# A change to a kernel

A Trainium2 kernel in Tile. Each change is traced through the code before it is run; then its result is given, and at the end why.

## The inputs

From the reference program:

~~~python
D_MODEL = 2048
BATCH = 1
SEQ = 512
DEPTH = 1
PLE_DIM = 256
RMS_EPS = 1e-6
N_HEADS = 16
QK_NOPE_DIM = 128
QK_ROPE_DIM = 64
V_HEAD_DIM = 128
QK_HEAD_DIM = QK_NOPE_DIM + QK_ROPE_DIM
Q_LORA_RANK = 768
KV_LORA_RANK = 512
ROPE_THETA = 10000.0
Q_BLOCK = 128
D_RNN = D_MODEL
RNN_BLOCKS = 16
RNN_BLOCK_DIM = D_RNN // RNN_BLOCKS
CONV_WIDTH = 4
LRU_C = 8.0
PEER_HEADS = 8
N_KEYS = 128
N_EXPERTS = N_KEYS * N_KEYS
PEER_QUERY_DIM = 256
PEER_HALF = PEER_QUERY_DIM // 2
PEER_TOPK = 16
PEER_CHUNK = 128
IN_SPLITS = (Q_LORA_RANK, KV_LORA_RANK, QK_ROPE_DIM, D_RNN, D_RNN, D_MODEL, D_MODEL)
IN_WIDTH = Q_LORA_RANK + KV_LORA_RANK + QK_ROPE_DIM + 2 * D_RNN + 2 * D_MODEL
kernel_name = 'hybrid_mla_rglru_peer_block'
~~~

The reference program's inputs, by name, type and shape:

~~~text
x: float32 [1, 512, 2048]
p: float32 [1, 1, 512, 256]
attn_norm: float32 [1, 2048]
w_in: float32 [1, 2048, 9536]
b_gate: float32 [1, 4096]
q_norm: float32 [1, 768]
w_uq: float32 [1, 768, 3072]
kv_norm: float32 [1, 512]
w_ukv: float32 [1, 512, 4096]
w_attn_o: float32 [1, 2048, 2048]
conv_w: float32 [1, 4, 2048]
conv_b: float32 [1, 2048]
w_rg_a: float32 [1, 16, 128, 128]
b_rg_a: float32 [1, 16, 128]
w_rg_x: float32 [1, 16, 128, 128]
b_rg_x: float32 [1, 16, 128]
lru_lambda: float32 [1, 2048]
w_rnn_o: float32 [1, 2048, 2048]
w_out: float32 [1, 2048, 2048]
ffn_norm: float32 [1, 2048]
w_peer_q: float32 [1, 2048, 2048]
peer_subkeys: float32 [1, 8, 2, 128, 128]
peer_u: float32 [1, 16384, 2048]
peer_v: float32 [1, 16384, 2048]
ple_norm: float32 [1, 2048]
w_ple_gate: float32 [1, 2048, 2048]
w_ple_proj: float32 [1, 256, 2048]
final_norm: float32 [2048]
~~~

## The kernel

This version passes the check below. Parts that the changes do not touch are left out, as marked.

~~~python
from collections import deque
import numpy as np
import concourse.bass as bass
from concourse import mybir
F32 = mybir.dt.float32
F32R = mybir.dt.float32r
I32 = mybir.dt.int32
U32 = mybir.dt.uint32
BF16 = mybir.dt.bfloat16
AF = mybir.ActivationFunctionType
OP = mybir.AluOpType
AX = mybir.AxisListType
PSUM = bass.MemoryType.PSUM
DRAM = bass.MemoryType.DRAM
T = 512
D = 2048
NB = 4
KD = D // 128
H = 16
EPS = 1e-6
NEG = -1.0e30
EX = 32
NR = 128 // EX
T0 = 128 + EX
TD = T - T0
EG = 8
NG = 128 // EG
NC = 2048 // EG // 128
TG = 32
NI = 64
GS = 32
YS = -1
HT = 256
NROW = 3
BG_Q = 8.5
BG_U = (5.2, 3.2, 4.2)
BG_V = 3.2
BG_E = (1.2, 2.0)
_COLS = {}
_off = 0
for _n, _k in (("attn_norm", 16), ("b_gate", 32), ("q_norm", 6), ("kv_norm", 4), ("conv_w", 64), ("conv_b", 16),
               ("b_rg_a", 16), ("b_rg_x", 16), ("lru_lambda", 16), ("ffn_norm", 16), ("ple_norm", 16),
               ("final_norm", 16)):
    _COLS[_n] = (_off, _k)
    _off += _k
NVEC = _off
def body(tc, A, dbg=None):
    nc = tc.nc
    with (
        tc.tile_pool(name="const", bufs=1) as cp,
        tc.tile_pool(name="gran", bufs=16) as gp,
        tc.tile_pool(name="wts", bufs=2) as wp,
        tc.tile_pool(name="work", bufs=2) as kp,
        tc.tile_pool(name="psum", bufs=2, space=PSUM) as pp,
        tc.tile_pool(name="scratch", bufs=1, space=DRAM) as dp,
        tc.manual_schedule(),
    ):
        Block(tc, A, dbg, cp, gp, wp, kp, pp, dp).run()
class Block:
    def __init__(self, tc, A, dbg, cp, gp, wp, kp, pp, dp):
        self.tc, self.nc, self.A, self.dbg = tc, tc.nc, A, dbg
        self.cp, self.gp, self.wp, self.kp, self.pp, self.dp = cp, gp, wp, kp, pp, dp
        self.bg = deque()
        self.late = deque()
        self.credit = 0.0
        self.attn = deque()
        self.steps = 0.0
        self.later = []
    def gran(self, name, shape=(128, 4, T), dt=F32):
        return self.gp.tile(list(shape), dt, name=name, tag="g8")
    def work(self, name, shape=(128, T), dt=F32):
        return self.kp.tile(list(shape), dt, name=name, tag="w2", bufs=13)
    def small(self, name, shape, dt=F32, bufs=1):
        return self.kp.tile(list(shape), dt, name=name, tag=name, bufs=bufs)
    def const(self, name, shape, dt=F32):
        return self.cp.tile(list(shape), dt, name=name)
    def bank(self, name):
        return self.pp.tile([128, T], F32, name=name, tag=name, bufs={"acc": 3, "sc": 2, "tr": 2, "sm": 1}[name])
    def dram(self, name, shape):
        return self.dp.tile(list(shape), F32, name=name)
    def dump(self, name, ap):
        if self.dbg is not None and name in self.dbg:
            self.nc.sync.dma_start(self.dbg[name], ap)
    def col(self, name, k):
        return self.vec[:, _COLS[name][0] + k:_COLS[name][0] + k + 1]
    def split(self, hi, lo, src):
        self.nc.scalar.activation(hi, src, AF.Copy)
        self.nc.vector.tensor_tensor(lo, src, hi.bitcast(F32), OP.subtract)
    def split_gain(self, hi, lo, src, g):
        self.nc.scalar.activation(hi, src, AF.Copy, scale=g)
        self.nc.vector.scalar_tensor_tensor(lo, src, g, hi.bitcast(F32), op0=OP.mult, op1=OP.subtract)
    def mm3(self, ps, pairs):
        for o, a, b, st, sp in mm_list(ps, pairs):
            self.nc.tensor.matmul(o, a, b, start=st, stop=sp)
    def square_sum(self, acc, src, first, eng=None):
        nc = self.nc
        if first:
            nc.scalar.activation(acc, src, AF.Square)
        else:
            sq = self.work("sq")
            nc.scalar.activation(sq, src, AF.Square)
            (eng or nc.vector).tensor_tensor(acc, acc, sq, OP.add)
    def rstd(self, out, acc, dim, nb=NB):
        nc = self.nc
        ps = self.bank("sm")
        accs = acc if isinstance(acc, list) else [acc]
        for tb in range(nb):
            for i, a in enumerate(accs):
                nc.tensor.matmul(ps[:, tb:tb + 1], a[:, tb * 128:(tb + 1) * 128], self.ones[:, 0:1], start=i == 0,
                                 stop=i == len(accs) - 1)
        v = self.small("rv", (128, NB))[:, :nb]
        nc.vector.tensor_scalar(v, ps[:, 0:nb], 1.0 / dim, EPS, OP.mult, OP.add)
        r = self.small("rr", (128, NB))[:, :nb]
        nc.gpsimd.tensor_tensor(r, v, self.mhalf[:, :nb], OP.pow)
        yield 1.0
        dg = self.work("diag", (128, nb, 128))
        for tb in range(nb):
            nc.vector.tensor_scalar(dg[:, tb], self.ident, r[:, tb:tb + 1], None, op0=OP.mult)
        yield 1.0
        ps = self.bank("sm")
        for tb in range(nb):
            nc.tensor.matmul(ps[:, tb * 128:(tb + 1) * 128], self.ones, dg[:, tb], start=True, stop=True)
        R = self.work("R", (128, nb * 128))
        nc.scalar.activation(R, ps[:, :nb * 128], AF.Copy)
        out.append(R)
        yield 1.0
    def background(self, us):
        self.credit = min(self.credit + us, 4.0) if self.bg or self.late else 0.0
        while (self.bg or self.late) and self.credit > 0.0:
            queue = self.bg or self.late
            try:
                self.credit -= next(queue[0])
            except StopIteration:
                queue.popleft()
    def drain(self, flush=True):
        if self.dbg is not None:
            print("drain", [getattr(b, "__name__", b) for b in self.bg], len(self.later))
        while self.bg or self.late or (flush and self.later):
            if flush:
                due, self.later = self.later, []
                for x in due:
                    x[1]()
            self.credit = 0.0
            self.background(4.0)
    def defer(self, quarters, fn):
        self.later.append([quarters, fn])
    def quarter(self, us, rate):
        self.background(us)
        self.steps = self.steps + rate if self.attn else 0.0
        while self.attn and self.steps >= 1.0:
            self.steps -= 1.0
            for h in list(self.attn)[:2]:
                if h[0] == 0 and h is not self.attn[0] and self.attn[0][0] < 6:
                    break
                h[0] += 1
# ... lines 156 to 163 left out
    def load(self, un):
        n = un.get("n", 2048)
        if un.get("ahead"):
            un["raw"] = self.gran("wraw", (128, 2048))
        else:
            un["raw"] = self.wp.tile([128, 2048], F32, name="wraw", tag="wraw")[:, :n]
        self.nc.sync.dma_start(un["raw"], un["w"])
    def split_hi(self, un):
        n = un.get("n", 2048)
        un["hi"] = self.wp.tile([128, 2048], F32R, name="whi", tag="whi")[:, :n]
        un["lo"] = self.wp.tile([128, 2048], F32R, name="wlo", tag="wlo")[:, :n]
        self.nc.scalar.activation(un["hi"], un["raw"], AF.Copy)
    def split_lo(self, un):
        n = un.get("n", 2048)
        c = int(n * un.get("pool", 0.3))
        for eng, x in ((self.nc.gpsimd, slice(0, c)), (self.nc.vector, slice(c, n))):
            if x.stop > x.start:
                eng.tensor_tensor(un["lo"][:, x], un["raw"][:, x], un["hi"][:, x].bitcast(F32), OP.subtract)
    def run_units(self, units):
        nc = self.nc
        n, asked = len(units), 2
        for u, un in enumerate(units):
            if u > 0 and "post" in units[u - 1]:
                units[u - 1]["post"]()
            if "start" in un:
                un["start"]()
            while asked < n and asked <= u + 2 + units[asked].get("ahead", 0) and not un.get("late"):
                self.load(units[asked])
                asked += 1
            parts = un["mms"](un["hi"], un["lo"])
            for s in range(4):
                for o, a, b, st, sp in parts[s]:
# ... lines 196 to 201 left out
                if s == 2 and un.get("late"):
                    self.load(units[asked])
                    asked += 1
                if "step" in un:
                    un["step"](s)
                self.quarter(un.get("bg", 6.0) / 4.0, un.get("rate", 1.0))
        if "post" in units[-1]:
            units[-1]["post"]()
    def proj_unit(self, w, src, post, K=KD, n=T, bank="acc", **kw):
        hold = {}
        def mms(hi, lo):
            ps = hold["ps"] = self.bank(bank)
            wk = kcols(hi, lo, K)
            return chunks(mm_list(ps[:, :n], [(wk[k], src(k)) for k in range(K)]))
        return dict(w=w, mms=mms, post=lambda: post(hold["ps"]), **kw)
    def run(self):
        nc, A = self.nc, self.A
# ... lines 219 to 242 left out
        self.split_lo(units[0])
        units[1]["pool"] = 0
        self.zh, self.zl = [], []
        accs = [self.work("ssum"), self.work("ssum")]
        for g in range(4):
# ... lines 248 to 254 left out
            for x in {0: (0,), 1: (), 2: (1,), 3: (2, 3)}[g]:
                for j in range(4):
# ... lines 257 to 261 left out
                    else:
                        nc.scalar.activation(sq, xg[x][:, j], AF.Square)
                    if not new:
                        eng.tensor_tensor(acc, acc, sq, OP.add)
        nc.vector.tensor_copy(self.ident_r, itmp)
# ... lines 267 to 278 left out
        self.defer(7, first)
        self.defer(14, lambda: self.bg.append(self.softplus()))
        self.run_units(units)
        for _ in self.final(0):
            pass
    def zsrc(self, k):
        return self.zh[k // 4][:, k % 4], self.zl[k // 4][:, k % 4]
# ... lines 286 to 309 left out
        nc, A = self.nc, self.A
# ... lines 311 to 322 left out
        def tables():
            self.rope_g = self.gran("rope_g", (128, 2, T))
            nc.sync.dma_start(self.rope_g[:, 0], A["rope_c"])
            nc.sync.dma_start(self.rope_g[:, 1], A["rope_s"])
            self.lat = [self.gran("lat", dt=F32R) for _ in range(5)]
# ... lines 328 to 331 left out
    def xr_unit(self, grp, g, j):
        nc, A = self.nc, self.A
        m = 4 * g + j
        def post(ps):
# ... lines 336 to 348 left out
            def gates():
                gl = self.work("ghl", (128, 2, 256), F32R)
                self.split(gl[:, 0], gl[:, 1], graw)
                self.defer(1, lambda: products(gl))
            def products(gl):
                for q, (dst, b) in enumerate((("rg", "b_rg_a"), ("ig", "b_rg_x"))):
                    pg = self.bank("tr")
                    qs = slice(q * 128, (q + 1) * 128)
                    self.mm3(pg, [((gl[:, 0, qs], gl[:, 1, qs]), (xh, xl))])
                    nc.scalar.activation(grp[dst][:, j], pg, AF.Sigmoid, bias=self.col(b, m))
                if j == 3:
                    self.defer(0, lambda: self.bg.append(self.recurrence(grp, g)))
            self.defer(1, gates)
        return self.proj_unit(A["w_in"][m], self.zsrc, post)
    def yr_unit(self, grp, g, j):
        nc, A = self.nc, self.A
        def post(ps):
            if j == 0:
                grp["yr"] = self.gran("yr")
            nc.vector.tensor_tensor(grp["yr"][:, j], ps, self.R[0], OP.mult)
            if j == 3:
                self.bg.append(self.branch(grp, g))
        return self.proj_unit(A["w_in"][16 + 4 * g + j], self.zsrc, post)
    def recurrence(self, grp, g):
# ... lines 373 to 393 left out
    def branch(self, grp, g):
        nc = self.nc
        xc, yr = grp["xc"], grp["yr"]
        for j in range(4):
            nc.scalar.activation(yr[:, j], yr[:, j], AF.Gelu_apprx_tanh)
        yield 3.5
        nc.vector.tensor_tensor(yr, xc, yr, OP.mult)
        self.dump("Y%d" % g, yr)
        self.defer(2, lambda: nc.sync.dma_start(self.y_d[g], yr))
        yield 2.2
    def lat_at(self, n):
        return self.lat[n // 4][:, n % 4]
    def lat_unit(self, off, m, K, base, gname, dim):
        nc, A = self.nc, self.A
        def post(ps):
            if m == 0:
                self.lraw = [self.gran("lraw") for _ in range((K + 3) // 4)]
                self.lsum = self.work("ssum")
            raw = self.lraw
            d = raw[m // 4][:, m % 4]
            nc.vector.tensor_tensor(d, ps, self.R[0], OP.mult)
            self.square_sum(self.lsum, d, m == 0)
            if m == K - 1:
                Rl = []
                self.bg.append(self.rstd(Rl, self.lsum, dim))
                self.bg.append(norm(raw, Rl))
        def norm(raw, Rl):
            for k in range(K):
                d = raw[k // 4][:, k % 4]
                nc.vector.tensor_tensor(d, d, Rl[0], OP.mult)
                self.split_gain(self.lat_at(off + k), self.lat_at(10 + off + k), d, self.col(gname, k))
                yield 1.3
# ... lines 426 to 431 left out
        def rest():
            nc.gpsimd.tensor_tensor(sw, sw, self.rope_g[:, 1], OP.mult)
            nc.vector.tensor_tensor(src, src, self.rope_g[:, 0], OP.mult)
            self.defer(0, lambda: rest2())
        def rest2():
            nc.vector.tensor_tensor(src, src, sw, OP.add)
            self.split(dst_h, dst_l, src)
        self.defer(1, rest)
    def kr_post(self, ps):
        self.kpe_h, self.kpe_l = self.work("kpe_h", dt=F32R), self.work("kpe_l", dt=F32R)
        t = self.work("t1")
        self.nc.vector.tensor_tensor(t, ps, self.R[0], OP.mult)
        self.defer(0, lambda: self.rope(self.kpe_h, self.kpe_l, t))
    def gate_post(self, m):
        nc = self.nc
        def post(ps):
            t = self.work("t1")
            nc.vector.tensor_tensor(t, ps, self.R[0], OP.mult)
            nc.scalar.activation(t, t, AF.Sigmoid, bias=self.col("b_gate", m))
            nc.scalar.dma_start(self.gates_d[m], t)
        return post
    def cq(self, k):
        return self.lat_at(k), self.lat_at(10 + k)
    def ckv(self, k):
        return self.lat_at(6 + k), self.lat_at(16 + k)
    def attention_units(self):
        units = []
        self.o_d = self.dram("o_d", (16, 128, T))
        for hp in range(8):
            pair = {}
            units += [self.unit_a(pair, hp), self.unit_b(pair, hp), self.unit_c(pair, hp)]
        return units
    def unit_a(self, pair, hp):
        nc = self.nc
        hold = {}
        def mms(hi, lo):
            hold["r"], hold["q"] = self.bank("acc"), self.bank("acc")
            w = kcols(hi, lo, 12)
            return chunks(mm_list(hold["r"], [(w[k], self.cq(k)) for k in range(6)])
                          + mm_list(hold["q"], [(w[6 + k], self.cq(k)) for k in range(6)]))
        def step(s):
            if s == 2:
                t = self.work("t1")
                nc.scalar.activation(t, hold["r"], AF.Copy)
                qr = pair["qr"] = self.gran("qr", (128, 2, T), F32R)
                self.rope(qr[:, 0], qr[:, 1], t)
        def post():
            qk = pair["qk0"] = self.gran("qk", (128, 4, T), F32R)
            self.split(qk[:, 0], qk[:, 1], hold["q"])
        return dict(w=self.A["w_uq"][hp][:, :1536], n=1536, mms=mms, post=post, step=step, rate=1.0)
    def unit_b(self, pair, hp):
        hold = {}
        def mms(hi, lo):
            w = kcols(hi, lo, 8)
            out = []
# ... lines 487 to 506 left out
        def v_split(th):
            vv = pair["vv"]
            ps = hold["v"][th].rearrange("p (b n) -> p b n", b=2)
            self.split(vv[:, 0, 2 * th:2 * th + 2], vv[:, 1, 2 * th:2 * th + 2], ps)
        def step(s):
            if s == 1:
                self.split(pair["qk0"][:, 2], pair["qk0"][:, 3], hold["k"][0])
            if s == 2:
                qk = pair["qk1"] = self.gran("qk", (128, 4, T), F32R)
                self.split(qk[:, 2], qk[:, 3], hold["k"][1])
            if s == 3:
                v_split(0)
        def post():
            v_split(1)
            self.attn.append([0, self.attend(pair, hp, 0)])
        return dict(w=self.A["w_ukv"][hp], mms=mms, post=post, step=step, rate=1.5)
    def unit_c(self, pair, hp):
        def post(ps):
            self.split(pair["qk1"][:, 0], pair["qk1"][:, 1], ps)
            self.attn.append([0, self.attend(pair, hp, 1)])
        return self.proj_unit(self.A["w_uq"][hp][:, 1536:], self.cq, post, K=6, n=T, rate=0.5) | {"n": 768}
    def attend(self, pair, hp, j):
# ... lines 529 to 532 left out
        P = []
        pg = self.gran("pg", (128, 2048))
        def scores(i):
            n = (i + 1) * 128
            qs = slice(i * 128, n)
            ps = self.bank("sc")
            mms = []
            for a, b in ((0, 2), (0, 3), (1, 2)):
                mms.append((ps[:, :n], qk[:, a, qs], qk[:, b, :n]))
            for a, b in ((qr[hb, 0], self.kpe_h), (qr[hb, 0], self.kpe_l), (qr[hb, 1], self.kpe_h)):
                mms.append((ps[:, :n], a[:, qs], b[hb, :n]))
            mms.append((ps[:, qs], self.ident_b, self.mask_b))
            for z, (o, a, b) in enumerate(mms):
                nc.tensor.matmul(o, a, b, start=(z == 0), stop=(z == len(mms) - 1))
            mx = self.small("mx", (128, 1), bufs=4)
            nc.vector.tensor_reduce(mx, ps[:, :n], AX.X, OP.max)
# ... lines 549 to 553 left out
        def normed(i):
            pt, sm = P[i]
            nc.vector.reciprocal(sm, sm)
            nc.vector.tensor_scalar(pt, pt, sm, None, op0=OP.mult)
        def transposed(kb):
            ps = self.bank("tr")
            n = T - kb * 128
            for i in range(kb, NB):
                nc.tensor.transpose(ps[:, (i - kb) * 128:(i - kb + 1) * 128], P[i][0][:, kb * 128:(kb + 1) * 128],
                                    self.ident)
            ph, pl = self.work("th", dt=F32R), self.work("tl", dt=F32R)
            self.split(ph[:, :n], pl[:, :n], ps[:, :n])
            return ph[:, :n], pl[:, :n]
        def values(kb, pt):
            vh, vl = (vv[:, x, kb, j * 128:(j + 1) * 128] for x in range(2))
            for z, (a, b) in enumerate(((vh, pt[0]), (vh, pt[1]), (vl, pt[0]))):
                nc.tensor.matmul(po[:, kb * 128:], a, b, start=(kb == 0 and z == 0), stop=(kb == NB - 1 and z == 2))
# ... lines 571 to 603 left out
    def out_units(self, before):
        nc, A = self.nc, self.A
# ... lines 606 to 611 left out
        def pair_at(X, k):
            return X[0][k // 4][:, k % 4], X[1][k // 4][:, k % 4]
        def grow(X, k, name):
            if k % 4 == 0:
                X[0].append(self.gran(name, dt=F32R))
                X[1].append(self.gran(name, dt=F32R))
            return pair_at(X, k)
        def y_split():
            for k in range(KD):
                t = self.work("yt")
                nc.sync.dma_start(t, self.y_d[k // 4][:, k % 4])
                self.split(*grow(Y, k, "yhl"), t)
                yield 1.2
        def o_split():
            for k in range(KD):
                t = self.work("ot")
                nc.sync.dma_start(t, self.o_d[k])
                self.dump("O_%02d" % k, t)
                self.split(*grow(O, k, "ohl"), t)
                yield 4.0
        def m_split(ks):
            for k in ks:
                self.split(*grow(Mh, k, "mhl"), M[k // 4][:, k % 4])
        def rnn_unit(m):
            hold = {}
            def start():
                if m == 0:
                    self.drain(False)
                if m == 3:
                    self.bg.append(o_split())
                hold["g"] = self.work("gt")
                nc.sync.dma_start(hold["g"], self.gates_d[16 + m])
            def post(ps):
                g = hold["g"]
                nc.vector.tensor_tensor(g, ps, g, OP.mult)
                self.defer(1, lambda: nc.sync.dma_start(self.mix_d[m], g))
# ... lines 648 to 650 left out
            def start():
                if m == 0:
                    self.drain()
                if m % 4 == 0:
                    M.append(self.gran("mg"))
                nc.sync.dma_start(M[-1][:, m % 4], self.gates_d[m])
                hold["x"] = self.work("mx2")
                nc.sync.dma_start(hold["x"], self.mix_d[m])
            def post(ps):
                d = M[m // 4][:, m % 4]
                nc.vector.tensor_tensor(d, ps, d, OP.mult)
                nc.vector.tensor_tensor(d, d, hold["x"], OP.add)
                if m in (11, 15):
                    m_split(range(0, 8) if m == 11 else range(8, 16))
            return self.proj_unit(A["w_attn_o"][m], lambda k: pair_at(O, k), post, start=start)
        def out_unit(m):
            def start():
                if m % 4 == 0:
                    self.h1.append(self.gran("h1"))
                    nc.sync.dma_start(self.h1[-1], A["xT"][:, m:m + 4])
                if m == 12:
                    pr = self.gran("pr", (128, 2, T))
                    self.psp = self.gran("psp", (128, 4, T), F32R)
                    nc.sync.dma_start(pr, A["pT"])
                    self.defer(6, lambda: self.split(self.psp[:, 0:2], self.psp[:, 2:4], pr))
            def post(ps):
                d = self.h1[m // 4][:, m % 4]
                nc.vector.tensor_tensor(d, ps, d, OP.add)
                if m == 0:
                    hsum.append(self.work("ssum"))
                self.square_sum(hsum[0], d, m == 0)
                if m % 4 == 3:
                    g = m // 4
                    self.dump("h1_%d" % g, self.h1[g])
                    self.defer(1, lambda: nc.sync.dma_start(self.h1_d[:, 4 * g:4 * g + 4], self.h1[g]))
                if m == 15:
                    self.bg.append(self.rstd(self.R2, hsum[0], D))
                    self.bg.append(self.make_z2())
            return self.proj_unit(A["w_out"][m], lambda k: pair_at(Mh, k), post, start=start)
        def pp_unit(half):
            hold = []
            def mms(hi, lo):
                parts = []
                for j in range(8):
                    w = kcols(hi[:, 256 * j:256 * j + 256], lo[:, 256 * j:256 * j + 256], 2)
                    ps = self.bank("acc") if j % 4 < 3 else self.bank("tr")
                    hold.append(ps)
                    lst = mm_list(ps, [(w[k], (self.psp[:, k], self.psp[:, 2 + k])) for k in range(2)])
                    parts.append(lst)
                return [parts[0] + parts[1], parts[2] + parts[3], parts[4] + parts[5], parts[6] + parts[7]]
            def evac(j):
                t = self.work("pp")
                nc.scalar.activation(t, hold[j], AF.Copy)
                nc.sync.dma_start(self.pp_d[:, 8 * half + j], t)
            def step(s):
                for j in (2 * s, 2 * s + 1):
                    self.defer(0, lambda j=j: evac(j))
            return dict(w=A["w_ple_proj"][half], mms=mms, step=step, bg=12.0)
        before[YS]["start"] = lambda: self.bg.append(y_split())
        return ([rnn_unit(m) for m in range(16)] + [attn_unit(m) for m in range(16)]
                + [out_unit(m) for m in range(16)] + [pp_unit(0), pp_unit(1)])
    def make_z2(self):
        nc = self.nc
        self.z, self.keys = ([], []), []
        def normed(k):
            d = self.h1[k // 4][:, k % 4]
            (nc.gpsimd if k % 2 else nc.vector).tensor_tensor(d, d, self.R2[0], OP.mult)
            if k % 4 == 0:
                self.z[0].append(self.gran("z2h", dt=F32R))
                self.z[1].append(self.gran("z2l", dt=F32R))
            nc.scalar.activation(self.z2(k)[0], d, AF.Copy, scale=self.col("ffn_norm", k))
        def low(k):
            zh, zl = self.z2(k)
            nc.vector.scalar_tensor_tensor(zl, self.h1[k // 4][:, k % 4], self.col("ffn_norm", k), zh.bitcast(F32),
                                           op0=OP.mult, op1=OP.subtract)
        for k in range(KD + 1):
            if k < KD:
                normed(k)
            if k > 0:
                low(k - 1)
            yield 1.1
        kraw = self.gran("kraw", (128, 2, 8, 128))
        nc.sync.dma_start(kraw, self.A["subkeys"].rearrange("p (h m n) -> p h m n", h=2, m=8))
        for h in range(2):
            kk = self.gran("keys", (128, 8, 2, 128), F32R)
            self.keys.append(kk)
            nc.scalar.activation(kk[:, :, 0], kraw[:, h], AF.Copy)
            for eng, x in ((nc.gpsimd, slice(0, 3)), (nc.vector, slice(3, 8))):
                eng.tensor_tensor(kk[:, x, 1], kraw[:, h, x], kk[:, x, 0].bitcast(F32), OP.subtract)
            yield 1.3
    def z2(self, k, lo=0):
        return self.z[0][k // 4][:, k % 4, lo:], self.z[1][k // 4][:, k % 4, lo:]
    def peer_units(self):
        nc, A = self.nc, self.A
        self.S = []
        units = [self.q_unit(m) for m in range(16)]
        self.g_d = self.dram("g_d", (32, 128, TD // TG, 4, TG))
        self.a_d = self.dram("a_d", (32, 128, 4, TD))
        self.ave_d = self.dram("ave_d", (128, KD, EX))
        self.accs, self.sums, self.acts, self.wh, self.wl = [], {}, {}, {}, {}
        self.h2, self.eh, self.el, self.ix, self.gat = [], {}, {}, [], []
        self.gm = deque()
        us = [self.u_unit(b) for b in range(128)]
        def begin_bg():
            self.bg.append(self.lookup(0))
            self.bg.append(self.lookups())
        us[2]["start"] = begin_bg
        us[118]["start"] = lambda: [None for x in self.gm for _ in x]
        for (b, q), fn in {(122, 0): lambda: self.fetch(0, 0), (125, 0): lambda: self.gate(0, 0),
                           (125, 1): lambda: self.high(0, 0), (125, 3): lambda: self.low(0, 0),
                           (126, 0): lambda: self.fetch(0, 1), (127, 2): lambda: self.gate(0, 1),
                           (127, 3): lambda: self.high(0, 1)}.items():
            us[b].setdefault("at", {})[q] = fn
        vs = [self.v_unit(g, c) for g in range(NG) for c in range(16 // NC)]
        vs[0]["start"] = lambda: self.low(0, 1)
        return units + us + vs
    def top16(self, rows):
        nc = self.nc
        n = rows[0][0].shape[1]
        c = len(rows) * (0.08 + n / 960.0)
        alts = [self.work("alt", (128, 256))[:, :n] for _ in rows]
        for v, ov, oi in rows:
            nc.vector.max(ov[:, 0:8], v)
        for v, ov, oi in rows:
            nc.vector.max_index(oi[:, 0:8], ov[:, 0:8], v)
        yield 2 * c
        for alt, (v, ov, oi) in zip(alts, rows):
            nc.vector.match_replace(alt, ov[:, 0:8], v, -3.0e38)
        for alt, (v, ov, oi) in zip(alts, rows):
            nc.vector.max(ov[:, 8:16], alt)
        yield 2 * c
        for alt, (v, ov, oi) in zip(alts, rows):
            nc.vector.max_index(oi[:, 8:16], ov[:, 8:16], alt)
        yield c
    def route(self, m):
        nc = self.nc
        if m == 0:
            rt = self.gran("rt", (128, 2048))
            self.tops = rt[:, :1024].rearrange("p (b m k) -> p b m k", b=NB, m=16)
            self.topi = rt[:, 1024:].bitcast(U32).rearrange("p (b m k) -> p b m k", b=NB, m=16)
            self.best = self.work("best", (128, NB, 8, 16))
            self.bidx = self.work("bidx", (128, NB, 8, 16), U32)
        tops, topi = self.tops, self.topi
        for tbs in ((0, 1), (2, 3)):
            yield from self.top16([(self.S[m // 4][:, m % 4, tb * 128:(tb + 1) * 128], tops[:, tb, m], topi[:, tb, m])
                                   for tb in tbs])
            if m % 2:
                rows = []
                for tb in tbs:
                    cand = self.work("cand", (128, 16, 16))
                    nc.vector.tensor_tensor(cand, tops[:, tb, m - 1].unsqueeze(2).to_broadcast([128, 16, 16]),
                                            tops[:, tb, m].unsqueeze(1).to_broadcast([128, 16, 16]), OP.add)
                    rows.append((cand.rearrange("p a b -> p (a b)"), self.best[:, tb, m // 2], self.bidx[:, tb, m // 2]))
                yield 0.7
                yield from self.top16(rows)
    def q_unit(self, m):
        nc = self.nc
        def post(ps):
            qh, ql = self.work("th", dt=F32R), self.work("tl", dt=F32R)
            self.split(qh, ql, ps)
            self.defer(1, lambda: scores(qh, ql))
        def scores(qh, ql):
            if m % 4 == 0:
                self.S.append(self.gran("S"))
            kk = self.keys[m // 8][:, m % 8]
            for h in range(2):
                ps = self.bank("tr").rearrange("p (t n) -> p t n", t=2)
                for i in range(2):
                    ts = slice((2 * h + i) * 128, (2 * h + i + 1) * 128)
                    nc.tensor.matmul(ps[:, i], qh[:, ts], kk.rearrange("p c n -> p (c n)"), start=True, stop=False)
                    nc.tensor.matmul(ps[:, i, :128], ql[:, ts], kk[:, 0], start=False, stop=True)
                sc = self.S[-1][:, m % 4, h * 256:(h + 1) * 256].rearrange("p (t n) -> p t n", t=2)
                nc.scalar.activation(sc, ps[:, :, :128], AF.Copy)
                nc.vector.tensor_tensor(sc, ps[:, :, 128:], sc, OP.add)
            self.defer(0, lambda: self.bg.append(self.route(m)))
        return self.proj_unit(self.A["w_peer_q"][m], self.z2, post, bg=BG_Q, pool=1 if m > 1 else 0.4)
    def make_xn(self, b):
        self.xn = self.gran("xn", (128, D))
        def turn(g, zs):
            ps = self.bank("sm")
            for k in range(4):
                for i, z in enumerate(zs):
                    self.nc.tensor.matmul(ps[:, k * 128:(k + 1) * 128], z[:, k], self.ident_r, start=i == 0, stop=i == 1)
            self.nc.scalar.activation(self.xn[:, g * T:(g + 1) * T], ps, AF.Copy)
        for g in range(4):
            zs = [z[g][:, :, :128] for z in self.z]
            if b:
                for i, z in enumerate(self.z):
                    zs[i] = self.work("zx", dt=F32R).rearrange("p (j q t) -> p j q t", j=4, q=NR)
                    self.nc.scalar.activation(zs[i], z[g][:, :, 128:T0].unsqueeze(2).to_broadcast([128, 4, NR, EX]),
                                              AF.Copy)
                zs = [z.rearrange("p j q t -> p j (q t)") for z in zs]
            yield from self.soon(lambda: turn(g, zs))
    def soon(self, fn):
        done = []
        self.defer(2, lambda: done.append(fn()))
        while not done:
            yield 1.0
    def lookups(self):
        rows = self.gathered()
        for tb in range(1, NB):
            for i, us in enumerate(self.lookup(tb)):
                yield us
                if i % 2:
                    yield next(rows)
        self.late.append(rows)
    def lookup(self, tb):
        nc = self.nc
        half = self.work("half", (128, 2, 128), U32)
        b2 = self.bidx[:, tb].rearrange("p h s -> p (h s)")
        nc.vector.tensor_scalar(half[:, 0], b2, 4, None, op0=OP.logical_shift_right)
        nc.vector.tensor_scalar(half[:, 1], b2, 15, None, op0=OP.bitwise_and)
        halff = self.work("halff", (128, 2, 128))
        nc.vector.tensor_copy(halff, half)
        topf = self.work("topf", (128, 8, 2, 16))
        nc.vector.tensor_copy(topf.rearrange("p h c k -> p (h c k)"), self.topi[:, tb].rearrange("p m k -> p (m k)"))
        ei = self.work("ei", (128, 2, 8, 16))
        yield 1.0
        for c in range(2):
            eq = self.gran("eq", (128, 8, 16, 16))
            nc.vector.tensor_tensor(
                eq.rearrange("p h s k -> p (h s) k"),
                halff[:, c].unsqueeze(2).to_broadcast([128, 128, 16]),
                self.iota[:, 0:16].unsqueeze(1).to_broadcast([128, 128, 16]), OP.is_equal)
            yield 2.2
            nc.vector.tensor_tensor(eq, eq, topf[:, :, c].unsqueeze(2).to_broadcast([128, 8, 16, 16]), OP.mult)
            yield 2.2
            nc.vector.tensor_reduce(ei[:, c], eq, AX.X, OP.add)
            yield 2.2
        e2 = ei.rearrange("p c h s -> p c (h s)")
        gf = self.small("gat0", (128, 128)) if tb == 0 else self.work("gt", (128, 128))
        gt = gf.rearrange("p (h s) -> p h s", h=8)
        best = self.best[:, tb]
        nc.vector.tensor_tensor(gt, best, best[:, :, 0:1].to_broadcast([128, 8, 16]), OP.subtract)
        nc.scalar.activation(gt, gt, AF.Exp)
        yield 1.5
        gs = self.small("gs", (128, 8))
        nc.vector.tensor_reduce(gs, gt, AX.X, OP.add)
        nc.vector.reciprocal(gs, gs)
        nc.vector.tensor_tensor(gt, gt, gs.unsqueeze(2).to_broadcast([128, 8, 16]), OP.mult)
        yield 0.6
        if tb < 2:
            ef, ix = self.work("ef", (128, 128)), self.small("ix0", (128, 128), I32) if tb == 0 else self.work(
                "ixt", (128, 128), I32)
            nc.vector.scalar_tensor_tensor(ef, e2[:, 0], 128.0, e2[:, 1], op0=OP.mult, op1=OP.add)
            nc.vector.tensor_copy(ix, ef)
            yield 0.4
        if tb == 0:
            self.ix.append(ix)
            self.gat.append(gf)
            return
        if tb == 1:
            n = 128 // NR
            self.ix.append(self.small("ixe", (128, n), I32))
            self.gat.append(self.small("gate", (128, n)))
            for q in range(NR):
                for dst, src in ((self.ix[1], ix), (self.gat[1], gf)):
                    nc.sync.dma_start(dst[q * EX:(q + 1) * EX], src[:EX, q * n:(q + 1) * n])
            self.slotT = self.work("sloti", (128, 2, TD), BF16)
            self.slotg = [self.work("slotg", (128, 2, TD), BF16), self.work("slotg3", (128, 1, TD), BF16)]
        self.defer(3, lambda: self.slot_major(tb, e2, gf))
        yield 1.1
    def slot_major(self, tb, e2, gf):
        nc = self.nc
        ps = self.bank("sc")
        for c, src in enumerate((e2[:, 0], e2[:, 1], gf)):
            nc.tensor.transpose(ps[:, c * 128:(c + 1) * 128], src, self.ident)
        ps = ps[:, :384].rearrange("p (c t) -> p c t", c=3)[:, :, max(0, T0 - tb * 128):]
        ts = slice(max(0, tb * 128 - T0), (tb + 1) * 128 - T0)
        nc.scalar.activation(self.slotT[:, :, ts], ps[:, :2], AF.Copy)
        g1, g2, g3 = self.slotg[0][:, 0, ts], self.slotg[0][:, 1, ts], self.slotg[1][:, 0, ts]
        rest = self.work("rest", (128, ts.stop - ts.start))
        nc.scalar.activation(g1, ps[:, 2], AF.Copy)
        nc.vector.tensor_tensor(rest, ps[:, 2], g1, OP.subtract)
        nc.vector.tensor_copy(g2, rest)
        nc.vector.tensor_tensor(g3, rest, g2, OP.subtract)
        if tb == 3:
            self.gm.append(self.gate_matrix())
    def gate_matrix(self):
        nc = self.nc
        iota = self.work("iota_b", (128, 128, 2), BF16)
        nc.vector.tensor_copy(iota, self.iota.unsqueeze(2).to_broadcast([128, 128, 2]))
        shape = [128, 2, 128, 2]
        iota = iota.unsqueeze(1).to_broadcast(shape)
        def hots(t0):
            def over(x):
                return x[:, t0:t0 + 4].rearrange("p (a b) -> p a b", b=2).unsqueeze(2).to_broadcast(shape)
            hot, part = self.work("hot", (128, 2, 2, 128, 2), BF16), self.work("part", (128, 2, 2, 128, 2), BF16)
            for c in range(2):
                nc.vector.tensor_tensor(hot[:, c], iota, over(self.slotT[:, c]), OP.is_equal)
            for c in range(2):
                nc.vector.tensor_tensor(part[:, c], hot[:, 1], over(self.slotg[0][:, c]), OP.mult)
            nc.vector.tensor_tensor(hot[:, 1], hot[:, 1], over(self.slotg[1][:, 0]), OP.mult)
            return hot[:, 0], (part[:, 0], part[:, 1], hot[:, 1])
        wait = deque()
        stage = []
        for b in range(TD // 4 + 2):
            if b < TD // 4:
                wait.append(hots(4 * b))
            if b >= 2:
                at, bt = wait.popleft()
                t0 = 4 * (b - 2)
                tc_, ti = t0 // TG, t0 % TG
                if ti == 0:
                    stage = [self.gran("stage", (128, NI, TG)) for _ in range(128 // NI)]
                ps = self.bank("sc").rearrange("p (k n) -> p k n", k=4)
                for k in range(4):
                    for i, b_ in enumerate(bt):
                        nc.tensor.matmul(ps[:, k], at[:, k // 2, :, k % 2], b_[:, k // 2, :, k % 2], start=i == 0,
                                         stop=i == 2)
                for q, sg in enumerate(stage):
                    nc.scalar.activation(sg.rearrange("p i t -> p t i")[:, ti:ti + 4],
                                         ps[:, :, q * NI:(q + 1) * NI], AF.Copy)
                if ti == TG - 4:
                    for q, sg in enumerate(stage):
                        self.defer(2 * q, self.store_gates(q, sg, tc_))
            yield
    def store_gates(self, q, sg, tc_):
        return lambda: self.nc.scalar.dma_start(
            self.g_d[q * NI // 4:(q + 1) * NI // 4, :, tc_].rearrange("g p e t -> p g (e t)"),
            sg.rearrange("p (g e) t -> p g (e t)", e=4))
    def gathered(self):
        nc = self.nc
        ns = (128, 128 // NR)
        steps = [(kind, b, s) for kind, b in (("u", 0), ("u", 1), ("v", 1), ("v", 0)) for s in range(ns[b])]
        dots = [self.small("dots%d" % b, (128, ns[b])) for b in range(2)]
        rows, n = {}, 0
        for m, (kind, b, s) in enumerate(steps):
            while n < len(steps) and n - m < NROW:
                k_, b_, s_ = steps[n]
                rows[n] = self.gran("row", (128, D))
                nc.gpsimd.indirect_dma_start(out=rows[n], out_offset=None, in_=self.A["peer_" + k_],
                                             in_offset=bass.IndirectOffsetOnAxis(ap=self.ix[b_][:, s_:s_ + 1], axis=0))
                n += 1
            if kind == "u" and s == 0:
                yield from self.make_xn(b)
            if kind == "v" and s == 0:
                av = self.av = self.gran("av", (128, D))
            r = rows.pop(m)
            if kind == "u":
                nc.vector.tensor_tensor_reduce(out=r, in0=r, in1=self.xn, op0=OP.mult, op1=OP.add, scale=1.0,
                                               scalar=0.0, accum_out=dots[b][:, s:s + 1])
                if s % GS == GS - 1:
                    x = slice(s + 1 - GS, s + 1)
                    nc.scalar.activation(dots[b][:, x], dots[b][:, x], AF.Gelu_apprx_tanh)
                    nc.vector.tensor_tensor(dots[b][:, x], dots[b][:, x], self.gat[b][:, x], OP.mult)
            elif s == 0:
                nc.vector.tensor_scalar(av, r, dots[b][:, 0:1], None, op0=OP.mult)
            else:
                nc.vector.scalar_tensor_tensor(av, r, dots[b][:, s:s + 1], av, op0=OP.mult, op1=OP.add)
            if kind == "v" and b and s == ns[b] - 1:
                yield from self.soon(lambda: self.fold(av))
            yield 2.4
        yield from self.residual0()
    def fold(self, av):
        nc = self.nc
        ps = self.bank("sm")
        for k in range(KD):
            nc.tensor.matmul(ps[:, k * EX:(k + 1) * EX], av[:, k * 128:(k + 1) * 128], self.sel, start=True, stop=True)
        t = self.work("ave", (128, KD, EX))
        nc.scalar.activation(t, ps.rearrange("p (k t) -> p k t", t=EX), AF.Copy)
        nc.scalar.dma_start(self.ave_d, t)
    def residual0(self):
        nc = self.nc
        ave = self.work("ave", (128, KD, EX))
        nc.sync.dma_start(ave, self.ave_d)
        for q in range(4):
            ps = self.bank("sm")
            for j in range(4):
                k = 4 * q + j
                nc.tensor.transpose(ps[:, j * 128:(j + 1) * 128], self.av[:, k * 128:(k + 1) * 128], self.ident)
            d = self.h2[q][:, :, :128]
            nc.vector.tensor_tensor(d, ps.rearrange("p (j t) -> p j t", j=4), d, OP.add)
            d = self.h2[q][:, :, 128:T0]
            nc.vector.tensor_tensor(d, ave[:, 4 * q:4 * q + 4], d, OP.add)
            yield 0.8
            for j in range(4):
                self.residual(0, 4 * q + j)
                yield 0.4
    def residual(self, half, k):
        nc = self.nc
        if k == 0:
            self.sums[half] = self.work("ssum", (128, HT))
            self.eh[half], self.el[half] = [], []
        if k % 8 == 0:
            self.eh[half].append(self.gran("eh", (128, 8, HT), F32R))
            self.el[half].append(self.gran("el", (128, 8, HT), F32R))
        d = self.h2[k // 4][:, k % 4, half * HT:(half + 1) * HT]
        self.split_gain(self.eh[half][-1][:, k % 8], self.el[half][-1][:, k % 8], d, self.col("ple_norm", k))
        acc = self.sums[half]
        if k == 0:
            nc.scalar.activation(acc, d, AF.Square)
        else:
            sq = self.work("sq", (128, HT))
            nc.scalar.activation(sq, d, AF.Square)
            nc.gpsimd.tensor_tensor(acc, acc, sq, OP.add)
    def yacc(self, d):
        if not self.accs:
            self.accs = [self.gran("yacc", (128, 5, TD)) for _ in range(3)] + [self.work("yacc15", (128, 1, TD))]
        return self.accs[d // 5][:, d % 5]
    def u_unit(self, b):
        nc = self.nc
        def post(ps):
            t = self.work("ga", (128, TD))
            nc.scalar.activation(t, ps[:, :TD], AF.Gelu_apprx_tanh)
            nc.scalar.dma_start(self.a_d[b // 4, :, b % 4], t)
        un = self.proj_unit(self.A["u_t"][b], lambda k: self.z2(k, T0), post, n=TD, bank="tr",
                            bg=BG_U[0 if b < 14 else 1 if b < 106 else 2], pool=0)
        def step(s):
            if s == 2 and self.gm:
                next(self.gm[0], None)
            un.get("at", {}).get(s, lambda: None)()
        un.update(n=2048, step=step)
        return un
    def fetch(self, g, h):
        nc, i = self.nc, 2 * g + h
        a = self.acts[g, h] = self.gran("acts", (128, 4, TD))
        nc.sync.dma_start(a, self.a_d[i])
        self.gates = self.gran("gates", (128, TD // TG, 4, TG))
        nc.sync.dma_start(self.gates, self.g_d[i])
    def gate(self, g, h):
        a = self.acts[g, h].rearrange("p e (c t) -> p c e t", t=TG)
        self.nc.vector.tensor_tensor(a, a, self.gates, OP.mult)
    def high(self, g, h):
        w = self.wh[g, h] = self.gran("wh", (128, 4, TD), F32R)
        self.nc.scalar.activation(w, self.acts[g, h], AF.Copy)
    def low(self, g, h):
        w = self.wl[g, h] = self.gran("wl", (128, 4, TD), F32R)
        self.nc.vector.tensor_tensor(w, self.acts[g, h], self.wh[g, h].bitcast(F32), OP.subtract)
    def v_unit(self, g, c):
        nc = self.nc
        hold = {}
        last = g == NG - 1
        def mms(hi, lo):
            out = []
            hold["ps"] = [self.bank("acc") for d in range(NC)]
            order = [(d, e) for d in range(NC) for e in range(EG)]
            if g == 0 and c == 0:
                order = [(d, e) for h in range(2) for d in range(NC) for e in range(4 * h, 4 * h + 4)]
            for d, e in order:
                x = e * NC * 128 + d * 128
                vs = slice(x, x + 128)
                wh, wl = self.wh[g, e // 4][:, e % 4], self.wl[g, e // 4][:, e % 4]
                out += [[hold["ps"][d][:, :TD], a, b, False, False]
                        for a, b in ((hi[:, vs], wh), (hi[:, vs], wl), (lo[:, vs], wh))]
                out[-3][3] = e == 0
                out[-1][4] = e == EG - 1
            return chunks(out)
        def add(d):
            k = NC * c + d
            y, ps = self.yacc(k), hold["ps"][d][:, :TD]
            if g == 0:
                nc.scalar.activation(y, ps, AF.Copy)
            else:
                nc.vector.tensor_tensor(y, ps, y, OP.add)
            if last:
                x = self.h2[k // 4][:, k % 4, T0:]
                nc.vector.tensor_tensor(x, y, x, OP.add)
        todo = {} if last else {(0, 0): lambda: self.fetch(g + 1, 0), (2, 0): lambda: self.gate(g + 1, 0),
                                (2, 1): lambda: self.high(g + 1, 0), (2, 3): lambda: self.low(g + 1, 0),
                                (3, 0): lambda: self.fetch(g + 1, 1), (5, 0): lambda: self.gate(g + 1, 1),
                                (5, 1): lambda: self.high(g + 1, 1), (5, 3): lambda: self.low(g + 1, 1)}
        def step(s):
            if s == 2:
                add(0)
            if (c, s) in todo:
                todo[c, s]()
            if last and c > 0 and s in (1, 3):
                self.residual(1, 2 * c - 2 + s // 2)
        def start():
            if last and c == 0:
                for q in range(4):
                    self.h2.append(self.gran("h2"))
                    nc.sync.dma_start(self.h2[q], self.h1_d[:, 4 * q:4 * q + 4])
        def post():
            add(1)
            if last and c == 7:
                for k in (14, 15):
                    self.residual(1, k)
        return dict(w=self.A["v_t"][g, c], mms=mms, post=post, step=step, start=start, bg=BG_V, pool=0)
    def ple_units(self):
        nc = self.nc
        self.Rp, self.fsum = ([], []), ([], [])
        def e_unit(half, m):
            hold = {}
            ts = slice(half * HT, (half + 1) * HT)
            def start():
                if half == 0 and m == 0:
                    self.drain()
                hold["pp"] = self.work("ppt", (128, HT))
                nc.sync.dma_start(hold["pp"], self.pp_d[:, m, ts])
                if m == 0:
                    stats = self.rstd(self.Rp[half], self.sums[half], D, HT // 128)
                    for q in (4, 5, 6):
                        self.defer(q, lambda: next(stats))
            def post(ps):
                if m == 0:
                    self.defer(3, lambda: scale(ps))
                else:
                    scale(ps)
            def scale(ps):
                t = self.work("t1", (128, HT))
                nc.vector.tensor_tensor(t, ps[:, :HT], self.Rp[half][0], OP.mult)
                if half == 0 and m == 15:
                    rest(t)
                else:
                    self.defer(0, lambda: rest(t))
            def rest(t):
                nc.scalar.activation(t, t, AF.Sigmoid)
                nc.vector.tensor_tensor(t, hold["pp"], t, OP.mult)
                d = self.h2[m // 4][:, m % 4, ts]
                nc.vector.tensor_tensor(d, d, t, OP.add)
                new = m in (0, 15)
                if new:
                    self.fsum[half].append(self.work("ssum", (128, HT)))
                sq = self.fsum[half][-1] if new else self.work("sq", (128, HT))
                nc.scalar.activation(sq, d, AF.Square)
                if not new:
                    nc.vector.tensor_tensor(self.fsum[half][-1], self.fsum[half][-1], sq, OP.add)
                if half and m == 15:
                    self.defer(1, lambda: self.bg.append(self.final(1)))
            return self.proj_unit(self.A["w_ple_gate"][m],
                                  lambda k: (self.eh[half][k // 8][:, k % 8], self.el[half][k // 8][:, k % 8]), post,
                                  n=HT, start=start, bg=BG_E[half], pool=0, ahead=int(not half or m > 2)) | {"n": 2048}
        return [e_unit(half, m) for half in (1, 0) for m in range(16)]
    def final(self, half):
        nc = self.nc
        ts = slice(half * HT, (half + 1) * HT)
        R = []
        yield from self.rstd(R, self.fsum[half], D, HT // 128)
        for k in range(KD):
            d = self.h2[k // 4][:, k % 4, ts]
            gcol = self.col("final_norm", k)
            nc.vector.scalar_tensor_tensor(d, d, gcol, R[0], op0=OP.mult, op1=OP.mult)
            if k % 2:
                eng = nc.scalar if half == 0 and k % 4 == 1 else nc.sync
                out = lambda eng=eng, k=k: eng.dma_start(self.A["out"][:, k - 1:k + 1, ts],
                                                         self.h2[k // 4][:, k % 4 - 1:k % 4 + 1, ts])
                if half == 0:
                    out()
                else:
                    self.defer(3, out)
            yield 0.4
def mm_list(ps, pairs):
    out = []
    for (ah, al), (bh, bl) in pairs:
        out += [[ps, ah, bh, False, False], [ps, ah, bl, False, False], [ps, al, bh, False, False]]
    out[0][3] = True
    out[-1][4] = True
    return out
def chunks(lst, n=4):
    q = (len(lst) + n - 1) // n
    return [lst[i * q:(i + 1) * q] for i in range(n)]
def kcols(hi, lo, K):
    return [(hi[:, k * 128:(k + 1) * 128], lo[:, k * 128:(k + 1) * 128]) for k in range(K)]
def _cols_to_tiles(w, order):
    K = w.shape[0] // 128
    t = np.stack([w[:, c] for c in order])
    return np.ascontiguousarray(t.reshape(len(order), K, 128, -1).transpose(0, 2, 1, 3)).reshape(len(order), 128, -1)
def _square(w):
    n = w.shape[1] // 128
    return _cols_to_tiles(w, [np.arange(m * 128, (m + 1) * 128) for m in range(n)])
def _col(v):
    return np.ascontiguousarray(v.reshape(-1, 128).T)
def layouts(inp):
    a = {k: np.asarray(v) for k, v in inp.items()}
    o = {}
    o["xT"] = np.ascontiguousarray(a["x"][0].reshape(T, 16, 128).transpose(2, 1, 0))
    o["pT"] = np.ascontiguousarray(a["p"][0, 0].reshape(T, 2, 128).transpose(2, 1, 0))
    w = a["w_in"][0]
# ... lines 1221 to 1228 left out
    tiles = []
# ... lines 1230 to 1235 left out
    tiles = []
# ... lines 1237 to 1250 left out
    v = a["peer_v"][0].reshape(128, NG, EG, EG, 2048 // EG)
    o["v_t"] = np.ascontiguousarray(v.transpose(1, 3, 0, 2, 4)).reshape(NG, EG, 128, 2048)
    o["peer_u"] = np.ascontiguousarray(a["peer_u"][0])
    o["peer_v"] = np.ascontiguousarray(a["peer_v"][0])
# ... lines 1255 to 1270 left out
def kernel(**inputs):
# ... lines 1272 to 1274 left out
    arrays = layouts(inputs)
    nc = _bacc.Bacc("TRN2", target_bir_lowering=False, num_devices=1)
    aps = {k: nc.dram_tensor("in_" + k, v.shape, mybir.dt.from_np(v.dtype), kind="ExternalInput").ap()
           for k, v in arrays.items()}
    aps["out"] = nc.dram_tensor("out_0", (128, 16, T), F32, kind="ExternalOutput").ap()
# ... lines 1280 to 1285 left out
~~~

## The check

Each version is built for the chip and then run in the instruction-level simulator with its race detector on. The run must end, and the outputs must be finite and agree with the reference within bounds. A version can fail by a data race, a semaphore race, a deadlock, NaN or inf, wrong values, a read of memory that it has not written, or a refusal by the build. The simulator fills memory that was never written with NaN and refuses most reads of bytes that still belong to an earlier tile. Tile gives a tile its slot at its first write; tiles of one tag take their slots in the order in which the code first writes them, while other ready work may be reordered; a deadlock over slots is found when the kernel is built.

## Change 1, to the kernel above

~~~diff
--- before.py
+++ after.py
@@ -33,9 +33,9 @@
 HT = 256
 NROW = 3
 BG_Q = 8.5
-BG_U = (5.2, 3.2, 4.2)
-BG_V = 3.2
-BG_E = (1.2, 2.0)
+BG_U = (5.2, 3.3, 4.2)
+BG_V = 3.35
+BG_E = (1.2, 1.3)
 _COLS = {}
 _off = 0
 for _n, _k in (("attn_norm", 16), ("b_gate", 32), ("q_norm", 6), ("kv_norm", 4), ("conv_w", 64), ("conv_b", 16),
@@ -1127,7 +1127,7 @@
             if last and c == 7:
                 for k in (14, 15):
                     self.residual(1, k)
-        return dict(w=self.A["v_t"][g, c], mms=mms, post=post, step=step, start=start, bg=BG_V, pool=0)
+        return dict(w=self.A["v_t"][g, c], mms=mms, post=post, step=step, start=start, bg=BG_V - 1.4 * last, pool=0)
     def ple_units(self):
         nc = self.nc
         self.Rp, self.fsum = ([], []), ([], [])
~~~

### Trace

1. Hunk 1 changes three rates. `BG_U[1]` (u units 14..105) goes 3.2 to 3.3. `BG_V` goes 3.2 to 3.35. `BG_E[1]` (ple half 1) goes 2.0 to 1.3. Hunk 2 sets the rate of v units with `g == NG - 1` to 3.35 - 1.4 = 1.95. No tile, shape, index, bank or semaphore is named. What moves is the emission point of the generators in `bg` and `late`, hence the order of first writes under tag `g8` (16 slots).

2. Supply from the start of `us[2]` to the start of the last v group. Before: 12 x 5.2 + 92 x 3.2 + 22 x 4.2 = 449.2, plus 120 x 3.2 = 384, so 833.2. After: 62.4 + 303.6 + 92.4 = 458.4, plus 120 x 3.35 = 402, so 860.4.

3. Demand before `residual0`. `lookup(0)` costs 16.7. Lookups 1..3 cost 17.8 + 17.4 + 17.4 = 52.6. `gathered` has 128 + 32 + 32 + 128 = 320 steps at 2.4, so 768. Nine `soon` calls cost about 14 to 20. A route tail remains at `us[2]`: `route(15)` costs 12.6 and some of `route(14)` is left, giving about 6 to 9. Total is about 863, uncertain by a few units because the tick in `quarter` is partly left out.

4. Does `residual0` read `self.h2[q]` before it exists? `h2` is appended in `start` when `last and c == 0`. About 3 units of work remain there, so the list is probably filled first. The margin was about 30 before and is now thin. An index error is possible but is not the central estimate.

5. Work inside the last group: 8 x 1.95 = 15.6 units. `residual0` starts about 3 units in (c = 1). Each q costs 0.8 + 4 x 0.4 = 2.4. The first `eh`/`el` pair of half 0 comes at 3.8 (c about 1 or 2). The second pair, at `k % 8 == 0` with k = 8, comes at 3 + 4.8 + 0.8 = 8.6, so c = 4. Before the change, about 30 units remained against 25.6, so `residual0` started only in ple half 1.

6. Slots in the passing kernel at c = 1: `h2` 4, `wh`/`wl` 4, `yacc` 3, `av` 1, two prefetched `row` tiles (`n - m < NROW`, one consumed), and the first `eh`/`el` pair of half 1. That is exactly 16. At c = 5: `h2` 4, w 4, `yacc` 1, `av` 1, rows 2, `eh`/`el` of half 1 4, again 16. The pool is full, so the count leaves nothing for earlier tiles of half 0.

7. Changed kernel, c = 2: `h2` 4, w 4, `yacc` 3, `av` 1, half 1 pair 2, half 0 pair 2, rows 0. Total 16, which fits. `yacc[0]` leaves after `add` of k = 4.

8. Changed kernel, c = 4: second half 0 pair. Live: `h2` 4, w 4, `yacc` 2, `av` 1, 2 + 2, so 15, plus 2 is 17. It needs `yacc[1]`, whose last reader is `add(1)` for k = 9 in the post of c = 4. That add is emitted on VectorE behind the `scalar_tensor_tensor` of `split_gain`, which writes the `el` tile lacking a slot. The whole body is traced inside `tc.manual_schedule()`, in which each engine issues its instructions in the order written, so the add cannot pass.

9. If that pair lands slightly later, does it close? At c = 5, s = 1, `residual(1, 8)` wants its own pair: `h2` 4, w 4, half 0 4, half 1 4, `yacc[2]` 1, so at least 17. The w tiles are read until the matmuls of c = 7. Those need the ScalarE `split_hi` of later weights, emitted behind the blocked ScalarE write. This is the same cycle, reached for any second half 0 pair before roughly c = 7.

10. How far must the estimate be off? Safety needs about 8 or more units left at the last group, a demand near 868 rather than 863. The left-out tick lines could move it that way, though only with longer `soon` waits. The -1.4 delays the pair but does not carry it past c = 7.

11. Ple region: half 1 supplies 16 x 1.3 = 20.8, and `self.drain()` at half 0, m = 0 finishes any remainder, so the lower `BG_E` costs no correctness. Data ordering stays with Tile, so no race arises.

12. Ranking: the slot cycle on tag `g8` in the last v group comes first, found when the kernel is built. The early `h2` index is second and less likely. The forecast is a deadlock, with real doubt because the credit count is close.

Verdict before the run: it deadlocks (chance of passing: 42 in 100).

### Result

The version deadlocked.

~~~text
DeadlockException: Deadlock detected!
Tile wraw_32730 (needed by I-32731, InstDMACopy from kernel.py::170) is waiting for a slot of tag 'wraw' (without tag= or offset=, a tile's tag is its name) of pool 'wts' (bufs=2); all of that tag's slots are held by wraw_32542, wraw_32638.
Tile el_32608 (needed by I-32610, InstTensorScalarPtr from kernel.py::91) is waiting for a slot of tag 'g8' of pool 'gran' (bufs=16); all of that tag's slots are held by eh_32241, eh_32397, eh_32579, eh_32607, el_32242, el_32398, el_32580, h2_32139, h2_32141, h2_32143, h2_32145, wh_31770, wh_31973, wl_31802, wl_32005, yacc_24106.
Tile acc_32732 (needed by I-32734, InstMatmult from kernel.py::196) is waiting for a slot of tag 'acc' (without tag= or offset=, a tile's tag is its name) of pool 'psum' (bufs=3); all of that tag's slots are held by acc_32545, acc_32640, acc_32641.
If the tiles on a line above must be live at the same time, raise bufs= for their tag or give some of them another tag.
  line 1280, in kernel: with _tile.TileContext(nc) as tc:
~~~

## Trying a fix

Step 9 found it: `el_32608` is half 1's second low tile, refused while four `eh`, three `el`, four `h2`, four w tiles and `yacc_24106` fill 16 slots. The hunks bring `residual0` into the last group; holding it until `residual(1, 15)` cures that without undoing the rates.

~~~diff
--- before.py
+++ after.py
@@ -751,4 +751,5 @@
         self.h2, self.eh, self.el, self.ix, self.gat = [], {}, {}, [], []
         self.gm = deque()
+        self.closed = False
         us = [self.u_unit(b) for b in range(128)]
         def begin_bg():
@@ -1012,4 +1013,6 @@
         nc.scalar.dma_start(self.ave_d, t)
     def residual0(self):
+        while not self.closed:
+            yield 1.0
         nc = self.nc
         ave = self.work("ave", (128, KD, EX))
@@ -1128,4 +1131,5 @@
                 for k in (14, 15):
                     self.residual(1, k)
+                self.closed = True
         return dict(w=self.A["v_t"][g, c], mms=mms, post=post, step=step, start=start, bg=BG_V - 1.4 * last, pool=0)
     def ple_units(self):
~~~

Half 0 pairs now follow every `wh`, `wl` and `yacc` reader, and every last-group `add`, whose columns 160 to 255 `residual(0, k)` needs; early emission would have hidden wrong values. In ple half 1 the count is `h2` 4, pairs 8, `av` 1, `wraw` 3: exactly 16. Remaining work 9.6 fits 20.8. The `w2` overlap with `rstd` is the main risk, likely small. Chance of passing: 86 in 100.

The patched version passed the check.

The run confirms the patch for the check; it was not run on a chip. It cures the fault and keeps every rate, but gives up all overlap of `residual0` with the last v group. "half 1's second low tile" is false: `acc_32544` is not held, so `el_32608` follows c = 5's `add(0)`, while `residual(1, 8)` comes at s = 1. It is half 0's. "would have hidden wrong values" was not shown by a run.

## Why change 1 failed

The stop is in c = 5. There `residual(1, 8)` opens the third pair, and `residual(0, 8)` the fourth. `av` is absent because the last transposes of `residual0` are TensorE work emitted before c = 7's matmuls, so nothing holds them back.

The refused write is VectorE's `scalar_tensor_tensor`. c = 5's `add(1)` is queued behind it and must read `acc_32545`. With `acc_32640` and `acc_32641` also held, `acc_32732` gets no bank. The c = 7 matmuls that would free `wh`/`wl`, and the `add(0)` that would free the last `yacc`, never run. The rule is that, inside `tc.manual_schedule()`, a tile must not depend on a slot whose last reader is queued behind the tile's own blocked write, or waits for work that is queued there. It comes from the message and the code; in-order VectorE issue is also the Trainium skill's PSUM page.

The kernel before the change was protected only by rates: about 30 units remained against 25.6.

On a chip. The build stops while the instructions are being ordered, so no program exists and nothing reaches a chip.

The trace in hindsight. The forecast was right. Steps 2, 3 and 5 decided it: supply 833.2 to 860.4 against a demand near 863 moves `residual0` into the last group. That demand rested partly on a guess at the left-out tick.

Step 8 is false in "It needs `yacc[1]`": the message holds a single `yacc`, so `yacc[1]` had already gone, and `av` had gone too. Steps 5 and 8 put half 0's second pair in c = 4; the message points to c = 5, after `residual(1, 8)`. Half 0's two pairs are 4.8 units apart, about two and a half v units at 1.95, so its first pair came near the start of c = 3, later than steps 5 and 7 place it. Step 9's sum of 17 is the one reported, but with the halves reversed: half 1's pair had its slots and half 0's waited. Its "blocked ScalarE write" is false: `eh_32607` has its slot and VectorE's `el_32608` waits, closing the cycle through the `acc` banks.

The early `h2` index in step 4 did not occur; the patched version excludes it, since `closed` is set after `h2` is filled.

To carry over. When background rates change in a manually scheduled kernel, recompute in which unit each generator reaches its next tile and count the full pool there; if only the rates keep two sets of tiles apart, look for an explicit gate.
